# A change to a kernel

A Trainium2 kernel in raw Bass. Each change is traced through the code before it is run; then its result is given, and at the end why.

## The inputs

From the reference program:

~~~python
D_MODEL = 1024
BATCH = 1
SEQ = 256
DEPTH = 2
CHUNK = 64
N_META = 16
A_HEADS = 8
A_HEAD_DIM = 64
A_WIDTH = A_HEADS * A_HEAD_DIM
W_LORA = 64
A_LORA = 64
G_LORA = 128
A_IN = 3 * A_WIDTH + W_LORA + A_LORA + G_LORA
A_SPLITS = [A_WIDTH, 2 * A_WIDTH, 3 * A_WIDTH, 3 * A_WIDTH + W_LORA, 3 * A_WIDTH + W_LORA + A_LORA]
LNX_EPS = 64e-5
B_WIDTH = 512
CONV_WIDTH = 31
C_WIDTH = 512
POOL_WINDOWS = (2, 4, 8, 16)
C_GROUPS = len(POOL_WINDOWS)
C_GROUP_DIM = C_WIDTH // C_GROUPS
N_BRANCH = 3
IN_WIDTH = A_IN + 2 * B_WIDTH + C_WIDTH + N_BRANCH * D_MODEL
IN_SPLITS = [A_IN, A_IN + 2 * B_WIDTH, A_IN + 2 * B_WIDTH + C_WIDTH]
D_FF = 2816
N_EXPERTS = 8
TOP_K = 2
MOE_BLOCK = 256
N_DENSE = (DEPTH + 1) // 2
N_MOE = DEPTH // 2
RMS_EPS = 1e-6
LN_EPS = 1e-5
kernel_name = 'hybrid_stream_encoder_block'
~~~

The reference program's inputs, by name, type and shape:

~~~text
x: float32 [1, 256, 1024]
meta_tokens: float32 [16, 1024]
mix_norm_g: float32 [2, 1024]
w_in: float32 [2, 1024, 6400]
gate_b: float32 [2, 3072]
a_mu: float32 [2, 1792]
a_w0: float32 [2, 512]
a_w2: float32 [2, 64, 512]
a_a0: float32 [2, 512]
a_a2: float32 [2, 64, 512]
a_g2: float32 [2, 128, 512]
a_kk: float32 [2, 512]
a_ka: float32 [2, 512]
a_rk: float32 [2, 8, 64]
a_lnx_w: float32 [2, 512]
a_lnx_b: float32 [2, 512]
b_conv_w: float32 [2, 31, 1, 512]
b_conv_b: float32 [2, 512]
b_ln_g: float32 [2, 512]
b_ln_b: float32 [2, 512]
c_pool_w: float32 [2, 4, 128, 128]
c_scale: float32 [2, 512]
proj_a: float32 [2, 512, 1024]
proj_b: float32 [2, 512, 1024]
proj_c: float32 [2, 512, 1024]
w_out: float32 [2, 1024, 1024]
ffn_norm_g: float32 [2, 1024]
ffn_gate: float32 [1, 1024, 2816]
ffn_up: float32 [1, 1024, 2816]
ffn_down: float32 [1, 2816, 1024]
router_w: float32 [1, 1024, 8]
router_b: float32 [1, 8]
exp_gate: float32 [1, 8, 1024, 2816]
exp_up: float32 [1, 8, 1024, 2816]
exp_down: float32 [1, 8, 2816, 1024]
final_norm_g: float32 [1024]
~~~

## The kernel

This version passes the check below. Parts that the changes do not touch are left out, as marked.

~~~python
from contextlib import ExitStack
import numpy as np
import concourse.bass as bass
from concourse import mybir
F32 = mybir.dt.float32
U8 = mybir.dt.uint8
I32 = mybir.dt.int32
ALU = mybir.AluOpType
ACT = mybir.ActivationFunctionType
AX_X = mybir.AxisListType.X
P = 128
D = 1024
KD = D // P
SEQ = 256
META = 16
T = META + SEQ
DEPTH = 2
HD = 64
NPAIR = 4
AW = NPAIR * P
A_TILES, C_TILES, B_TILES = 14, 4, 8
A_IN = A_TILES * P
TAPS = 31
PADC = 16
F = 2816
FT = F // P
E = 8
SLOTS = 128
PASSES = SEQ // SLOTS
CHUNKS = [(0, META)] + [(META + i * HD, HD) for i in range(SEQ // HD)]
NCH = len(CHUNKS)
RMS_EPS, LN_EPS, LNX_EPS = 1e-6, 1e-5, 64e-5
DECAY = float(np.exp(-0.5))
COLS = dict(gate_b=(0, 24), w0=(24, 4), a0=(28, 4), mix_g=(32, 8), mu=(40, 14), kk=(54, 4), ka=(58, 4), rk=(62, 4),
            lnx_w=(66, 4), lnx_b=(70, 4), conv_b=(74, 4), b_g=(78, 4), b_b=(82, 4), c_scale=(86, 4), ffn_g=(90, 8))
NPAR = 98
CF = dict(ident=(0, 128), head_mean=(128, 128), d_mean=(256, 128), c_mean=(384, 128), strict64=(512, 128),
          incl64=(640, 64), strict16=(704, 32), incl16=(736, 16), inv_win=(752, 64), before=(816, 128),
          ones=(944, 128), slot=(1072, 128), eps=(1200, 3))
NCF = 1203
CU_SCAN = 0
CU_64 = T * NPAIR
CU_16 = CU_64 + 6 * 2 * 128
NCU = CU_16 + 4 * 2 * 32
ARENA = 37632
RING = 11
UNIT = 1024
Z_ORDER = [12, 13, 4, 5, 6, 7, 0, 1, 2, 3, 8, 9, 10, 11] + [22, 23, 24, 25] + list(range(14, 22))
W_IN_UNITS = 26
MIX_UNITS = W_IN_UNITS + 3 * 4 * 3 + 8
FFN_UNITS = 11 * 4 + FT
MOE_UNIT0 = 2 * MIX_UNITS + FFN_UNITS
assert FFN_UNITS % RING == 0
def constants():
    f = np.zeros((P, NCF), np.float32)
    u = np.zeros((P, NCU), np.float32)
    def put(name, a):
        f[:a.shape[0], CF[name][0]:CF[name][0] + a.shape[1]] = a
# ... lines 59 to 75 left out
    put("inv_win", np.tile(np.concatenate([1.0 / np.minimum(np.arange(1, 17), 2 << j) for j in range(4)])[None], (P, 1)))
    put("before", i[:, None] < i[None])
    put("ones", np.ones((P, P)))
    put("slot", np.tile(i[None], (P, 1)))
    put("eps", np.tile(np.array([RMS_EPS, LN_EPS, LNX_EPS])[None], (P, 1)))
    starts = np.ones(T)
    starts[[o for o, _ in CHUNKS]] = 0
    u[:, CU_SCAN:CU_SCAN + NPAIR * T] = np.tile(starts, NPAIR)[None]
    return f, u
def build(nc, x, meta, w_in, lora, g2, pool_w, params, conv_w, proj_a, proj_b, proj_c, w_out,
          ffn_gate, ffn_up, ffn_down, router_w, router_b, exp_gate, exp_up, exp_down, final_g, const_f, const_u, out):
    ctx = ExitStack()
    with ctx:
        def sb(name, cols, dt=F32):
            return ctx.enter_context(nc.sbuf_tensor(name, [P, cols], dt))
        def sem(name):
            return ctx.enter_context(nc.semaphore(name))
        ps = ctx.enter_context(nc.psum_tensor("ps", [P, 8, 512], F32))
        ring = sb("ring", RING * UNIT)
# ... lines 95 to 103 left out
        rout_w = sb("rout_w", KD * E)
        rout_b = sb("rout_b", E)
        arena = sb("arena", ARENA)
        at = [0]
        def take(n):
            v = arena[:, at[0]:at[0] + n]
            at[0] += n
            return v
        hT = take(KD * T).rearrange("p (k t) -> p k t", k=KD)
        nT = take(KD * T).rearrange("p (k t) -> p k t", k=KD)
        mixer_at = at[0]
        merged_flat = take(KD * T)
        merged = merged_flat.rearrange("p (k t) -> p k t", k=KD)
        sq = merged
        pool1 = merged_flat[:, 0:4 * (T + PADC)].rearrange("p (j t) -> p j t", j=4)
        pool2 = merged_flat[:, 4 * (T + PADC):7 * (T + PADC)].rearrange("p (j t) -> p j t", j=3)
        stage = arena[:, at[0]:at[0] + NCU]
        za = take(A_TILES * (T + 1)).rearrange("p (j t) -> p j t", j=A_TILES)
        zr, zk, zv = (za[:, 4 * i:4 * i + 4, 1:T + 1] for i in range(3))
        yA, bonus = zr, zk
        chunk_at = at[0]
        region = take(2 * 4608)
        tmp = [region[:, i * NPAIR * T:(i + 1) * NPAIR * T] for i in range(7)]
        tm = [t.rearrange("p (j t) -> p j t", j=NPAIR) for t in tmp]
        xt = region[:, 0:3 * D].rearrange("p (i d) -> p i d", i=3)
        bd_a, bd_b, bd_k, bd_v, pair_ar = (take(2 * NPAIR * T) for _ in range(5))
        zc = take(NPAIR * (T + PADC)).rearrange("p (j t) -> p j t", j=NPAIR)
        glu = take(NPAIR * (T + TAPS - 1)).rearrange("p (j t) -> p j t", j=NPAIR)
        yB_flat = take(NPAIR * T)
        yB = yB_flat.rearrange("p (j t) -> p j t", j=NPAIR)
        yC = take(NPAIR * T).rearrange("p (j t) -> p j t", j=NPAIR)
        th2 = take(2 * T).rearrange("p (j t) -> p j t", j=2)
        state = take(NPAIR * P).rearrange("p (j v) -> p j v", j=NPAIR)
        chunk_decay = take(NCH * NPAIR).rearrange("p (c j) -> p c j", c=NCH)
        nrm = take(T)
        mixer_end = at[0]
        def cb(b, slot, w, rows, n=1):
            o = b * 4608 + slot * 512
            return region[0:rows, o:o + 4 * w].rearrange("p (j c) -> p j c", j=NPAIR)
        at[0] = mixer_at + KD * T
        hid_flat = take(FT * T)
        hid = hid_flat.rearrange("p (f t) -> p f t", f=FT)
        hid_e = hid_flat[:, 0:FT * SLOTS].rearrange("p (f s) -> p f s", f=FT)
        fth = take(4 * T).rearrange("p (r t) -> p r t", r=4)
        ftm = take(2 * T).rearrange("p (r t) -> p r t", r=2)
        ntok = take(2 * D).rearrange("p (i d) -> p i d", i=2)
        hres = take(2 * D).rearrange("p (i d) -> p i d", i=2)
        xe_flat = take(KD * SLOTS)
        xe = xe_flat.rearrange("p (k s) -> p k s", k=KD)
        ye = take(D)
        pick = take(2 * SLOTS).rearrange("p (i s) -> p i s", i=2)
        pickw = take(2 * SLOTS).rearrange("p (i s) -> p i s", i=2)
        pickT = take(2 * P)
        lg, eq1, eq2, first1, first2, cnt1, lg2, gw, sel, pos0, pos1 = (
            take(2 * E).rearrange("p (i e) -> p i e", i=2) for _ in range(11))
        mx = take(2 * 6).rearrange("p (i c) -> p i c", c=6)
        count_f = take(E)
        count_i = take(E)
        fg = take(D)
        ssq = take(4)
        assert at[0] <= mixer_end, (at[0], mixer_end)
        def c_(name, rows=P):
            return cf[0:rows, CF[name][0]:CF[name][0] + CF[name][1]]
        def p_(l, name, j=None):
            o, w = COLS[name]
            o += l * NPAR
            return par[:, o:o + w] if j is None else par[:, o + j:o + j + 1]
        def wide(ap, n):
            return ap.unsqueeze(2).broadcast_to([ap.shape[0], ap.shape[1], n])
        def block(buf, rows, j, o, n):
            return buf[0:rows, j * 2 * T + 2 * o:j * 2 * T + 2 * o + 2 * n]
        def halves(buf, part, h, o, n, chunks):
            v = buf[part, :].rearrange("p (j c) -> p j c", j=NPAIR)[:, :, 2 * o:2 * o + 2 * n * chunks]
            return v.rearrange("p j (c h n) -> p j c h n", h=2, n=n)[:, :, :, h]
        def cols(v, part, o, n, chunks):
            return v[part, :, o:o + n * chunks].rearrange("p j (c n) -> p j c n", n=n)
        ALLP, LOW, HIGH = slice(0, P), slice(0, HD), slice(HD, P)
        SPANS = [(0, META, 1), (META, HD, NCH - 1)]
# ... lines 182 to 186 left out
        ring_used = sem("ring_used")
# ... lines 188 to 207 left out
        w_prod, w_dve, w_act = sem("w_prod"), sem("w_dve"), sem("w_act")
# ... lines 209 to 218 left out
        hu_ready, hu_gate, hu_taken = sem("hu_ready"), sem("hu_gate"), sem("hu_taken")
        down_ready, down_taken = sem("down_ready"), sem("down_taken")
        tr_ready, tr_taken, res_taken = sem("tr_ready"), sem("tr_taken"), sem("res_taken")
        logit_ready, gap_ready, gap_exp = sem("logit_ready"), sem("gap_ready"), sem("gap_exp")
        sel_ready, pos_ready, route_done = sem("sel_ready"), sem("pos_ready"), sem("route_done")
        pick_ready, gather_ready, gather_taken = sem("pick_ready"), sem("gather_ready"), sem("gather_taken")
        moe_step = sem("moe_step")
        y_ready, y_taken = sem("y_ready"), sem("y_taken")
        scat_ready, scat_taken = sem("scat_ready"), sem("scat_taken")
        fin_sq, fin_done, out_sent = sem("fin_sq"), sem("fin_done"), sem("out_sent")
        CONST_DMAS = 4
        def c0_of(l):
            return 0 if l < DEPTH - 1 else META
        def levels(n):
            return 5 if n == HD else 3
        GROUPS = [[0, 1], [2, 3], [4]]
# ... lines 235 to 253 left out
        ORDER = wkv_schedule()
        prod_at = {key: i + 1 for i, key in enumerate(ORDER)}
        def taker(g):
            return "act" if g in ("TB", "TK", "TV", "TN", "R", "U", "Y") or g[0] == "W" else "dve"
# ... lines 258 to 261 left out
        def wkv_count(l, c, g):
            return l * len(ORDER) + prod_at[(c, g)]
        def taken(eng, l, c, g):
            if taker(g) == "act":
                eng.wait_ge(w_act, l * len(act_at) + act_at[(c, g)])
            else:
                eng.wait_ge(w_dve, l * len(dve_at) + dve_at[(c, g)])
        BANK = {"M1": 0, "M2": 1, "TB": 2, "TK": 3, "TV": 0, "TN": 1, "W": 2, "P": 3, "Q": 0, "R": 1, "U": 2, "Y": 3, "S": 0}
        def kind_of(g):
            return g[0] if g[0] in "WPQ" else g
        def before_in_bank(c, g):
            seq = [k for k in ORDER if k[0] % 2 == c % 2]
            for k in reversed(seq[:seq.index((c, g))]):
                if BANK[kind_of(k[1])] == BANK[kind_of(g)]:
                    return k
            return None
        def mr(b, which, rows):
            at_ = b * 4608 + S_MR * 512 + which * 256
            return region[0:rows, at_:at_ + 2 * rows].rearrange("p (j c) -> p j c", j=NPAIR)
        S_W, S_NT, S_X, S_XT, S_MAK, S_MR, S_V, S_B, S_K = range(9)
        blk = ctx.enter_context(nc.Block())
        @blk.sync
        def _(sp):
            def slot(u):
                return ring[:, (u % RING) * UNIT:(u % RING + 1) * UNIT]
            def unit(u, shape, src, n=0):
                if not isinstance(n, int) or u >= RING:
                    sp.wait_ge(ring_used, u - RING + 1 + n * FFN_UNITS)
                dst = slot(u) if shape is None else slot(u).rearrange("p (k c) -> p k c", k=shape)
                sp.dma_start(dst, src).then_inc(ring_in[u % RING], 16)
            def columns(u, w, c, n=0):
                v = w.rearrange("(k p) c -> p k c", p=P)
                for h in range(2):
                    unit(u + h, 4, v[:, 4 * h:4 * h + 4, c:c + 256], n)
            def swiglu_units(u, wg, wu, wd, n=0):
                for g in range(FT // 2):
                    columns(u, wg, 256 * g, n)
                    columns(u + 2, wu, 256 * g, n)
                    u += 4
                for ft in range(FT):
                    unit(u, None, wd[ft * P:(ft + 1) * P, :], n)
                    u += 1
# ... lines 304 to 318 left out
                    u += FFN_UNITS
            assert u == MOE_UNIT0
            wg, wu, wd = (w.rearrange("a e r c -> (a e) r c") for w in (exp_gate, exp_up, exp_down))
            with sp.Fori(0, E) as e:
                swiglu_units(MOE_UNIT0, *(w[bass.ds(e, 1)].rearrange("a r c -> (a r) c") for w in (wg, wu, wd)), n=e)
            sp.wait_ge(route_done, 1)
            with sp.register("passes") as passes:
                sp.reg_mov(passes, E)
                for q in range(1, PASSES):
                    with sp.Fori(0, E) as e:
                        count = sp.value_load(count_i[0:1, bass.ds(e, 1)].bitcast(I32))
                        with sp.If(count > q * SLOTS):
                            n = sp.snap(passes)
                            swiglu_units(MOE_UNIT0, *(w[bass.ds(e, 1)].rearrange("a r c -> (a r) c") for w in (wg, wu, wd)), n=n)
                            sp.reg_add(passes, passes, 1)
            sp.wait_ge(fin_done, 2)
            for i in range(2):
                sp.dma_start(out[0, i * P:(i + 1) * P, :], ntok[:, i, :]).then_inc(out_sent, 16)
            sp.wait_ge(out_sent, 32)
        @blk.gpsimd
        def _(pool):
# ... lines 340 to 348 left out
            def small(l):
                pool.dma_start(lora_w[:, :], lora[l]).then_inc(small_in, 16)
                pool.dma_start(g2_w[:, :], g2[l]).then_inc(small_in, 16)
                pool.dma_start(pool_wt[:, :].rearrange("p (j d) -> p j d", j=NPAIR),
                               pool_w[l].rearrange("j c d -> c j d")).then_inc(small_in, 16)
# ... lines 354 to 380 left out
        def _(pe):
# ... lines 382 to 384 left out
            def open_unit(u, n=0):
                if isinstance(n, int):
                    pe.wait_ge(ring_in[u % RING], 16 * (u // RING + 1))
                else:
                    pe.wait_ge(ring_in[u % RING], 16 * (u // RING + 1) + n * (16 * (FFN_UNITS // RING)))
                first_of_unit[0] = u > 0
                return ring[:, (u % RING) * UNIT:(u % RING + 1) * UNIT]
            def mmu(*a, **k):
                ins = mm(*a, **k)
                if first_of_unit[0]:
                    ins.then_inc(ring_used, 1)
                first_of_unit[0] = False
                return ins
            def column_pair(u, outs, rhs, n=0):
                for h in range(2):
                    w = open_unit(u + h, n).rearrange("p (k c) -> p k c", k=4)
                    for i, o in enumerate(outs):
                        for k in range(4):
                            last = mmu(o, w[:, k, i * P:(i + 1) * P], rhs(4 * h + k),
                                       start=(h == 0 and k == 0), stop=(h == 1 and k == 3))
                        if h == 1:
                            yield i, last
            def ssq(m, c0):
                pe.wait_ge(sq_done, m + 1)
                for k in range(KD):
                    last = mm(ps[:, 7, 0:T - c0], c_("d_mean"), sq[:, k, c0:T], start=(k == 0), stop=(k == KD - 1))
                last.then_inc(ssq_ready, 1)
# ... lines 412 to 420 left out
            for l in range(DEPTH):
# ... lines 422 to 466 left out
                for c, g in ORDER:
# ... lines 468 to 475 left out
                    X, XT, NT, W = (cb(b, s, rows, rows) for s in (S_X, S_XT, S_NT, S_W))
                    V, B_, K_ = (cb(b, s, P, rows) for s in (S_V, S_B, S_K))
                    MAK = cb(b, S_MAK, rows, rows)
                    MRB, MRK = mr(b, 0, rows), mr(b, 1, rows)
# ... lines 480 to 513 left out
                            last = nc.tensor.transpose(bank[0:rows, j * rows:(j + 1) * rows], W[:, j, :], c_("ident", rows)[:, 0:rows])
# ... lines 515 to 592 left out
                if l == 0:
                    for g in range(FT // 2):
                        b4 = 4 * (g % 2)
                        if g >= 2:
                            pe.wait_ge(hu_taken, 2 * (g - 1))
                        for t, last in column_pair(u, [ps[:, b4, 0:T], ps[:, b4 + 1, 0:T]], lambda k: nT[:, k, :]):
                            pass
                        for t, last in column_pair(u + 2, [ps[:, b4 + 2, 0:T], ps[:, b4 + 3, 0:T]], lambda k: nT[:, k, :]):
                            last.then_inc(hu_ready, 1)
                        u += 4
                    pe.wait_ge(hu_taken, FT)
                    for ft in range(FT):
                        w = open_unit(u)
# ... lines 606 to 609 left out
            N = SEQ
            for i, src in enumerate((nT, hT)):
                for tt in range(2):
                    for h in range(2):
                        for k in range(4):
                            last = nc.tensor.transpose(ps[:, 4 * i + 2 * tt + h, k * P:(k + 1) * P],
                                                       src[:, 4 * h + k, META + tt * P:META + (tt + 1) * P], ident)
                        last.then_inc(tr_ready, 1)
            pe.wait_ge(moe_in, 48)
            pe.wait_ge(tr_taken, 4)
            pe.wait_ge(res_taken, 4)
            for tt in range(2):
                for k in range(KD):
                    last = mm(ps[:, 0, tt * E:(tt + 1) * E], nT[:, k, META + tt * P:META + (tt + 1) * P],
                              rout_w[:, k * E:(k + 1) * E], start=(k == 0), stop=(k == KD - 1))
            last.then_inc(logit_ready, 1)
            pe.wait_ge(sel_ready, 1)
            mm(ps[:, 1, 0:E], c_("before"), sel[:, 0, :], start=True, stop=True)
            mm(ps[:, 1, E:2 * E], c_("ones"), sel[:, 0, :], start=True, stop=False)
            mm(ps[:, 1, E:2 * E], c_("before"), sel[:, 1, :], start=False, stop=True)
            mm(ps[:, 1, 2 * E:3 * E], c_("ones"), sel[:, 0, :], start=True, stop=False)
            mm(ps[:, 1, 2 * E:3 * E], c_("ones"), sel[:, 1, :], start=False, stop=True).then_inc(pos_ready, 1)
            pe.wait_ge(route_done, 1)
            def expert_pass(n):
                pe.wait_ge(pick_ready, n * 1 + 1)
                for tt in range(2):
                    last = nc.tensor.transpose(ps[:, 6, tt * P:(tt + 1) * P], pickw[:, tt, :], ident)
                last.then_inc(gather_ready, 1)
                for h in range(2):
                    for k in range(4):
                        for tt in range(2):
                            last = mm(ps[:, 4 + h, k * P:(k + 1) * P], ntok[:, tt, (4 * h + k) * P:(4 * h + k + 1) * P],
                                      pick[:, tt, :], start=(tt == 0), stop=(tt == 1))
                    last.then_inc(gather_ready, 1)
                pe.wait_ge(gather_taken, n * 3 + 3)
                u = MOE_UNIT0
                for g in range(FT // 2):
                    b2 = 2 * (g % 2)
                    if g >= 2:
                        pe.wait_ge(hu_taken, n * FT + FT + 2 * (g - 1))
                    for t, last in column_pair(u, [ps[:, b2, 0:SLOTS], ps[:, b2 + 1, 0:SLOTS]], lambda k: xe[:, k, :], n):
                        pass
                    for t, last in column_pair(u + 2, [ps[:, b2, SLOTS:2 * SLOTS], ps[:, b2 + 1, SLOTS:2 * SLOTS]], lambda k: xe[:, k, :], n):
                        last.then_inc(hu_ready, 1)
                    u += 4
                for ft in range(FT):
                    if ft in (0, FT - 2):
                        pe.wait_ge(hu_taken, n * FT + FT + (FT - 2 if ft == 0 else FT))
                    w = open_unit(u, n)
                    for h in range(2):
                        last = mmu(ps[:, 6 + h, :], hid_e[:, ft, :], w[:, h * 512:(h + 1) * 512], start=(ft == 0), stop=(ft == FT - 1))
                    u += 1
                last.then_inc(y_ready, 1)
                pe.wait_ge(y_taken, n * 2 + 2)
                for tt in range(2):
                    for h in range(2):
                        mm(ps[:, 4 + 2 * tt + h, :], pickT[:, tt * P:(tt + 1) * P], ye[:, h * 512:(h + 1) * 512],
                           start=True, stop=True).then_inc(scat_ready, 1)
                pe.wait_ge(scat_taken, n * 4 + 4)
            with pe.Fori(0, E) as e:
                expert_pass(e)
# ... lines 671 to 679 left out
        def _(act):
# ... lines 681 to 684 left out
            act.dma_start(cf[:, :], const_f).then_inc(const_in, 16)
            act.dma_start(par[:, :].rearrange("p (l c) -> p l c", l=DEPTH), params.rearrange("l p c -> p l c")).then_inc(const_in, 16)
            act.dma_start(stage, const_u).then_inc(const_in, 16)
            act.dma_start(taps[:, :].rearrange("p (l c) -> p l c", l=DEPTH), conv_w.rearrange("l p c -> p l c")).then_inc(const_in, 16)
            def squares(m, c0):
                act.wait_ge(h_ready, m + 1)
                af(sq[:, :, c0:T], hT[:, :, c0:T], ACT.Square).then_inc(sq_done, 1)
                act.wait_ge(ssq_ready, m + 1)
                af(nrm[:, c0:T], ps[:, 7, 0:T - c0], ACT.Sqrt, bias=eps(0)).then_inc(root_done, 1)
            def eps(i):
                return c_("eps")[:, i:i + 1]
            act.wait_ge(const_in, 16 * CONST_DMAS)
            for l in range(DEPTH):
# ... lines 698 to 764 left out
                for i in range(24):
# ... lines 766 to 777 left out
                    j = 8 * b + i % 8
                    af(th2[:, i % 2, c0:T], ps[:, 2 * (i % 2) + 1, 0:T - c0], ACT.Tanh, scale=0.5, bias=half[:, j:j + 1]).then_inc(gate_done, 1)
                squares(2 * l + 1, c0)
                if l == 0:
                    for ft in range(FT):
                        act.wait_ge(hu_ready, ft + 1)
                        if ft >= 4:
                            act.wait_ge(hu_taken, ft - 3)
                        af(fth[:, ft % 4, :], ps[:, 4 * (ft // 2 % 2) + ft % 2, 0:T], ACT.Tanh, scale=0.5).then_inc(hu_gate, 1)
            for i in range(4):
                act.wait_ge(tr_ready, i + 1)
                af(ntok[:, i // 2, i % 2 * 512:(i % 2 + 1) * 512], ps[:, i, :], ACT.Copy).then_inc(tr_taken, 1)
            act.wait_ge(gap_ready, 1)
            af(mx[:, :, 3], mx[:, :, 2], ACT.Exp).then_inc(gap_exp, 1)
            act.wait_ge(route_done, 1)
            def expert_pass(n):
                act.wait_ge(gather_ready, n * 3 + 1)
                af(pickT, ps[:, 6, 0:2 * P], ACT.Copy).then_inc(gather_taken, 1)
                for h in range(2):
                    act.wait_ge(gather_ready, n * 3 + 2 + h)
                    af(xe[:, 4 * h:4 * h + 4, :], ps[:, 4 + h, :].rearrange("p (k s) -> p k s", k=4), ACT.Copy).then_inc(gather_taken, 1)
                for ft in range(FT):
                    act.wait_ge(hu_ready, n * FT + FT + ft + 1)
                    act.wait_ge(hu_taken, n * FT + FT + ft - 3)
                    af(fth[:, ft % 4, 0:SLOTS], ps[:, 2 * (ft // 2 % 2) + ft % 2, 0:SLOTS], ACT.Tanh, scale=0.5).then_inc(hu_gate, 1)
                act.wait_ge(y_ready, n + 1)
                for h in range(2):
                    af(ye[:, h * 512:(h + 1) * 512], ps[:, 6 + h, :], ACT.Copy).then_inc(y_taken, 1)
            with act.Fori(0, E) as e:
                expert_pass(e)
            with act.register("passes") as passes:
                act.reg_mov(passes, E)
                for q in range(1, PASSES):
                    with act.Fori(0, E) as e:
                        count = act.value_load(count_i[0:1, bass.ds(e, 1)].bitcast(I32))
                        with act.If(count > q * SLOTS):
                            expert_pass(act.snap(passes))
                            act.reg_add(passes, passes, 1)
                act.wait_ge(scat_taken, act.snap(passes) * 4)
            for i in range(2):
                af(xe_flat, hres[:, i, :], ACT.Square, accum_out=ssq[:, i:i + 1]).then_inc(fin_sq, 1)
                act.wait_ge(fin_sq, i + 1)
            for i in range(2):
                af(ssq[:, i:i + 1], ssq[:, i:i + 1], ACT.Sqrt, scale=1.0 / D, bias=eps(0)).then_inc(root_done, 1)
        @blk.vector
        def _(dve):
# ... lines 824 to 827 left out
            def mark(semaphore):
                counts[semaphore.name] = counts.get(semaphore.name, 0) + 1
                latest[:] = [semaphore, counts[semaphore.name]]
            def settle():
                dve.wait_ge(*latest)
            def op(ins):
                steps[0] += 1
                ins.then_inc(dve_step, 1)
                mark(dve_step)
                return steps[0]
            def link(ins):
                dve.wait_ge(dve_step, op(ins))
            def norm(m, g, l, c0):
                dve.wait_ge(root_done, 5 * l + (1 if m % 2 == 0 else 5))
                settle()
                link(v.reciprocal(nrm[:, c0:T], nrm[:, c0:T]))
                settle()
                for k in range(KD):
                    v.scalar_tensor_tensor(nT[:, k, c0:T], hT[:, k, c0:T], p_(l, g, k), nrm[:, c0:T], ALU.mult, ALU.mult).then_inc(n_ready, 1)
                    mark(n_ready)
# ... lines 848 to 856 left out
            for l in range(DEPTH):
# ... lines 858 to 865 left out
                def mix(tiles, scratch):
                    a, n = tiles[0], len(tiles)
                    settle()
                    link(v.tensor_tensor(scratch[:, 0:n, :], za[:, a:a + n, 0:T], za[:, a:a + n, 1:T + 1], ALU.subtract))
                    settle()
                    for i, j in enumerate(tiles):
                        last = v.scalar_tensor_tensor(za[:, j, 1:T + 1], scratch[:, i, :], p_(l, "mu", j), za[:, j, 1:T + 1], ALU.mult, ALU.add)
                        if j != tiles[-1]:
                            op(last)
                    return last
# ... lines 876 to 904 left out
                W_ = T + PADC
# ... lines 906 to 1142 left out
            def first_max(src, m, eq, first):
                settle()
                link(v.tensor_reduce(m, src, AX_X, ALU.max))
                settle()
                link(v.tensor_tensor(eq, src, both(m), ALU.is_equal))
                settle()
                for i in range(2):
                    last = op(v.tensor_tensor_scan(cnt1[:, i, :], c_("ones")[:, 0:E], eq[:, i, :], 0.0, ALU.mult, ALU.add))
                dve.wait_ge(dve_step, last)
                settle()
                link(v.scalar_tensor_tensor(first, cnt1, 1.0, eq, ALU.is_equal, ALU.mult))
# ... lines 1154 to 1191 left out
            def expert_pass(e, n, pos):
                for tt in range(2):
                    v.tensor_scalar(pick[:, tt, :], c_("slot"), pos[:, tt, bass.ds(e, 1)], None, ALU.is_equal)
                for tt in range(2):
                    last = v.tensor_scalar(pickw[:, tt, :], c_("slot"), pos[:, tt, bass.ds(e, 1)], gw[:, tt, bass.ds(e, 1)], ALU.is_equal, ALU.mult)
                last.then_inc(pick_ready, 1)
                for ft in range(FT):
                    b2 = 2 * (ft // 2 % 2) + ft % 2
                    dve.wait_ge(hu_gate, n * FT + FT + ft + 1)
                    dve.wait_ge(hu_taken, n * FT + FT + ft)
                    v.scalar_tensor_tensor(ftm[:, ft % 2, 0:SLOTS], fth[:, ft % 4, 0:SLOTS], 1.0, ps[:, b2, 0:SLOTS], ALU.add, ALU.mult).then_inc(moe_step, 1)
                    dve.wait_ge(moe_step, n * FT + ft + 1)
                    v.scalar_tensor_tensor(hid_e[:, ft, :], ftm[:, ft % 2, 0:SLOTS], 0.5, ps[:, b2, SLOTS:2 * SLOTS], ALU.mult, ALU.mult).then_inc(hu_taken, 1)
                for tt in range(2):
                    for h in range(2):
                        dve.wait_ge(scat_ready, n * 4 + 2 * tt + h + 1)
                        part = hres[:, tt, h * 512:(h + 1) * 512]
                        v.tensor_tensor(part, part, ps[:, 4 + 2 * tt + h, :], ALU.add).then_inc(scat_taken, 1)
                dve.wait_ge(scat_taken, n * 4 + 4)
            with dve.Fori(0, E) as e:
                expert_pass(e, e, pos0)
# ... lines 1213 to 1220 left out
            for i in range(2):
                dve.wait_ge(root_done, 5 * DEPTH + 1 + i)
                link(v.reciprocal(ssq[:, i:i + 1], ssq[:, i:i + 1]))
                v.scalar_tensor_tensor(ntok[:, i, :], hres[:, i, :], ssq[:, i:i + 1], fg, ALU.mult, ALU.mult).then_inc(fin_done, 1)
def kernel(**inputs):
    import concourse.bacc as bacc
    from concourse.bass_utils import run_bass_kernel_spmd
    a = {k: np.asarray(v) for k, v in inputs.items()}
    def channels(v):
        return np.transpose(v.reshape(DEPTH, -1, P), (0, 2, 1))
# ... lines 1231 to 1244 left out
    for name, v in arrays.items():
        given[f"in_{name}"] = np.ascontiguousarray(v)
        args.append(nc.dram_tensor(f"in_{name}", v.shape, mybir.dt.from_np(v.dtype), kind="ExternalInput").ap())
    args.append(nc.dram_tensor("out_0", (1, SEQ, D), F32, kind="ExternalOutput").ap())
# ... lines 1249 to 1252 left out
~~~

## The check

Each version is built for the chip and then run in the instruction-level simulator with its race detector on. The run must end, and the outputs must be finite and agree with the reference within bounds. A version can fail by a data race, a semaphore race, a deadlock, NaN or inf, wrong values, a read of memory that it has not written, or a refusal by the build. The simulator fills memory that was never written with NaN and refuses most reads of bytes that still belong to an earlier tile.

## Change 1, to the kernel above

~~~diff
--- before.py
+++ after.py
@@ -3,6 +3,7 @@
 import concourse.bass as bass
 from concourse import mybir
 F32 = mybir.dt.float32
+F32R = mybir.dt.float32r
 U8 = mybir.dt.uint8
 I32 = mybir.dt.int32
 ALU = mybir.AluOpType
@@ -27,6 +28,8 @@
 E = 8
 SLOTS = 128
 PASSES = SEQ // SLOTS
+FG = F // 256
+SPLITS = 3
 CHUNKS = [(0, META)] + [(META + i * HD, HD) for i in range(SEQ // HD)]
 NCH = len(CHUNKS)
 RMS_EPS, LN_EPS, LNX_EPS = 1e-6, 1e-5, 64e-5
@@ -42,8 +45,10 @@
 CU_64 = T * NPAIR
 CU_16 = CU_64 + 6 * 2 * 128
 NCU = CU_16 + 4 * 2 * 32
-ARENA = 37632
-RING = 11
+ARENA = 33088
+RING = 6
+ERING = 22
+EARLY = 8
 UNIT = 1024
 Z_ORDER = [12, 13, 4, 5, 6, 7, 0, 1, 2, 3, 8, 9, 10, 11] + [22, 23, 24, 25] + list(range(14, 22))
 W_IN_UNITS = 26
@@ -104,6 +109,7 @@
         rout_w = sb("rout_w", KD * E)
         rout_b = sb("rout_b", E)
         arena = sb("arena", ARENA)
+        split = sb("split", SPLITS * 2 * UNIT + 2 * KD * SLOTS + 2 * 2 * 256, F32R)
         at = [0]
         def take(n):
             v = arena[:, at[0]:at[0] + n]
@@ -112,11 +118,6 @@
         hT = take(KD * T).rearrange("p (k t) -> p k t", k=KD)
         nT = take(KD * T).rearrange("p (k t) -> p k t", k=KD)
         mixer_at = at[0]
-        merged_flat = take(KD * T)
-        merged = merged_flat.rearrange("p (k t) -> p k t", k=KD)
-        sq = merged
-        pool1 = merged_flat[:, 0:4 * (T + PADC)].rearrange("p (j t) -> p j t", j=4)
-        pool2 = merged_flat[:, 4 * (T + PADC):7 * (T + PADC)].rearrange("p (j t) -> p j t", j=3)
         stage = arena[:, at[0]:at[0] + NCU]
         za = take(A_TILES * (T + 1)).rearrange("p (j t) -> p j t", j=A_TILES)
         zr, zk, zv = (za[:, 4 * i:4 * i + 4, 1:T + 1] for i in range(3))
@@ -125,13 +126,17 @@
         region = take(2 * 4608)
         tmp = [region[:, i * NPAIR * T:(i + 1) * NPAIR * T] for i in range(7)]
         tm = [t.rearrange("p (j t) -> p j t", j=NPAIR) for t in tmp]
+        merged = region[:, 5 * NPAIR * T:7 * NPAIR * T].rearrange("p (k t) -> p k t", k=KD)
         xt = region[:, 0:3 * D].rearrange("p (i d) -> p i d", i=3)
         bd_a, bd_b, bd_k, bd_v, pair_ar = (take(2 * NPAIR * T) for _ in range(5))
+        sq = pair_ar.rearrange("p (k t) -> p k t", k=KD)
+        pool1 = pair_ar[:, 0:4 * (T + PADC)].rearrange("p (j t) -> p j t", j=4)
+        pool2 = pair_ar[:, 4 * (T + PADC):7 * (T + PADC)].rearrange("p (j t) -> p j t", j=3)
         zc = take(NPAIR * (T + PADC)).rearrange("p (j t) -> p j t", j=NPAIR)
         glu = take(NPAIR * (T + TAPS - 1)).rearrange("p (j t) -> p j t", j=NPAIR)
         yB_flat = take(NPAIR * T)
         yB = yB_flat.rearrange("p (j t) -> p j t", j=NPAIR)
-        yC = take(NPAIR * T).rearrange("p (j t) -> p j t", j=NPAIR)
+        yC = zc[:, :, PADC:]
         th2 = take(2 * T).rearrange("p (j t) -> p j t", j=2)
         state = take(NPAIR * P).rearrange("p (j v) -> p j v", j=NPAIR)
         chunk_decay = take(NCH * NPAIR).rearrange("p (c j) -> p c j", c=NCH)
@@ -140,16 +145,27 @@
         def cb(b, slot, w, rows, n=1):
             o = b * 4608 + slot * 512
             return region[0:rows, o:o + 4 * w].rearrange("p (j c) -> p j c", j=NPAIR)
-        at[0] = mixer_at + KD * T
+        at[0] = mixer_at
         hid_flat = take(FT * T)
         hid = hid_flat.rearrange("p (f t) -> p f t", f=FT)
-        hid_e = hid_flat[:, 0:FT * SLOTS].rearrange("p (f s) -> p f s", f=FT)
         fth = take(4 * T).rearrange("p (r t) -> p r t", r=4)
         ftm = take(2 * T).rearrange("p (r t) -> p r t", r=2)
+        assert at[0] <= mixer_end
+        bd_at = chunk_at + 2 * 4608
+        tail_at = bd_at + 5 * 2 * NPAIR * T
+        eslots = [arena[:, bd_at + i * UNIT:bd_at + (i + 1) * UNIT] for i in range(EARLY)]
+        eslots += [ring[:, u % RING * UNIT:(u % RING + 1) * UNIT] for u in range(MOE_UNIT0, MOE_UNIT0 + RING)]
+        for i in range(2 * KD * T // UNIT):
+            eslots.append(arena[:, i * UNIT:(i + 1) * UNIT])
+        for i in range((mixer_end - tail_at) // UNIT):
+            eslots.append(arena[:, tail_at + i * UNIT:tail_at + (i + 1) * UNIT])
+        assert EARLY * UNIT <= 4 * 2 * NPAIR * T and len(eslots) >= ERING, len(eslots)
+        at[0] = mixer_at
+        hid_t = take(F)
+        eth = take(2 * 256).rearrange("p (r c) -> p r c", r=2)
+        etm = take(2 * 256).rearrange("p (r c) -> p r c", r=2)
         ntok = take(2 * D).rearrange("p (i d) -> p i d", i=2)
         hres = take(2 * D).rearrange("p (i d) -> p i d", i=2)
-        xe_flat = take(KD * SLOTS)
-        xe = xe_flat.rearrange("p (k s) -> p k s", k=KD)
         ye = take(D)
         pick = take(2 * SLOTS).rearrange("p (i s) -> p i s", i=2)
         pickw = take(2 * SLOTS).rearrange("p (i s) -> p i s", i=2)
@@ -157,11 +173,18 @@
         lg, eq1, eq2, first1, first2, cnt1, lg2, gw, sel, pos0, pos1 = (
             take(2 * E).rearrange("p (i e) -> p i e", i=2) for _ in range(11))
         mx = take(2 * 6).rearrange("p (i c) -> p i c", c=6)
-        count_f = take(E)
         count_i = take(E)
         fg = take(D)
         ssq = take(4)
-        assert at[0] <= mixer_end, (at[0], mixer_end)
+        assert at[0] <= bd_at, (at[0], bd_at)
+        if len(eslots) < ERING:
+            eslots.append(arena[:, at[0]:at[0] + UNIT])
+        def parts(o, n, buffers):
+            return [[split[:, o + (2 * b + i) * n:o + (2 * b + i + 1) * n] for i in range(2)] for b in range(buffers)]
+        wsplit = parts(0, UNIT, SPLITS)
+        xe_s = parts(SPLITS * 2 * UNIT, KD * SLOTS, 1)[0]
+        hid_s = parts(SPLITS * 2 * UNIT + 2 * KD * SLOTS, 256, 2)
+        YBANK = {(0, 0): 4, (1, 0): 5, (0, 1): 2, (1, 1): 3}
         def c_(name, rows=P):
             return cf[0:rows, CF[name][0]:CF[name][0] + CF[name][1]]
         def p_(l, name, j=None):
@@ -223,6 +246,12 @@
         sel_ready, pos_ready, route_done = sem("sel_ready"), sem("pos_ready"), sem("route_done")
         pick_ready, gather_ready, gather_taken = sem("pick_ready"), sem("gather_ready"), sem("gather_taken")
         moe_step = sem("moe_step")
+        ering_in = [sem(f"ering_in{i}") for i in range(ERING)]
+        w_hi = sem("w_hi")
+        split_used = sem("split_used")
+        egate_tanh, ehid_done = sem("egate_tanh"), sem("ehid_done")
+        ehid_tr, ehid_hi, ehid_lo = sem("ehid_tr"), sem("ehid_hi"), sem("ehid_lo")
+        xe_lo_done = sem("xe_lo_done")
         y_ready, y_taken = sem("y_ready"), sem("y_taken")
         scat_ready, scat_taken = sem("scat_ready"), sem("scat_taken")
         fin_sq, fin_done, out_sent = sem("fin_sq"), sem("fin_done"), sem("out_sent")
@@ -319,8 +348,32 @@
                     u += FFN_UNITS
             assert u == MOE_UNIT0
             wg, wu, wd = (w.rearrange("a e r c -> (a e) r c") for w in (exp_gate, exp_up, exp_down))
-            with sp.Fori(0, E) as e:
-                swiglu_units(MOE_UNIT0, *(w[bass.ds(e, 1)].rearrange("a r c -> (a r) c") for w in (wg, wu, wd)), n=e)
+            def expert_units(e, n, first, last):
+                g_, u_, d_ = (w[bass.ds(e, 1)].rearrange("a r c -> (a r) c") for w in (wg, wu, wd))
+                gv, uv = (w.rearrange("(k p) c -> p k c", p=P) for w in (g_, u_))
+                for i in range(first, last):
+                    if not isinstance(n, int) or i >= ERING:
+                        sp.wait_ge(ring_used, MOE_UNIT0 + i - ERING + 1 + n * FFN_UNITS)
+                    elif i < EARLY:
+                        sp.wait_ge(w_prod, DEPTH * len(ORDER))
+                    elif i < EARLY + RING:
+                        sp.wait_ge(ring_used, MOE_UNIT0 + (i - EARLY) - RING + 1)
+                    else:
+                        sp.wait_ge(tr_ready, 8)
+                        sp.wait_ge(logit_ready, 1)
+                    dst = eslots[i % ERING]
+                    if i < 4 * FG:
+                        g, r_ = divmod(i, 4)
+                        v, h = ((gv, uv)[r_ // 2], r_ % 2)
+                        sp.dma_start(dst.rearrange("p (k c) -> p k c", k=4), v[:, 4 * h:4 * h + 4, 256 * g:256 * g + 256]).then_inc(ering_in[i % ERING], 16)
+                    else:
+                        ft = i - 4 * FG
+                        sp.dma_start(dst, d_[ft * P:(ft + 1) * P, :]).then_inc(ering_in[i % ERING], 16)
+            expert_units(0, 0, 0, ERING)
+            with sp.Fori(0, E - 1) as e:
+                expert_units(e, e, ERING, FFN_UNITS)
+                expert_units(e + 1, e + 1, 0, ERING)
+            expert_units(E - 1, E - 1, ERING, FFN_UNITS)
             sp.wait_ge(route_done, 1)
             with sp.register("passes") as passes:
                 sp.reg_mov(passes, E)
@@ -328,8 +381,7 @@
                     with sp.Fori(0, E) as e:
                         count = sp.value_load(count_i[0:1, bass.ds(e, 1)].bitcast(I32))
                         with sp.If(count > q * SLOTS):
-                            n = sp.snap(passes)
-                            swiglu_units(MOE_UNIT0, *(w[bass.ds(e, 1)].rearrange("a r c -> (a r) c") for w in (wg, wu, wd)), n=n)
+                            expert_units(e, sp.snap(passes), 0, FFN_UNITS)
                             sp.reg_add(passes, passes, 1)
             sp.wait_ge(fin_done, 2)
             for i in range(2):
@@ -614,6 +666,10 @@
                         for k in range(4):
                             last = nc.tensor.transpose(ps[:, 4 * i + 2 * tt + h, k * P:(k + 1) * P],
                                                        src[:, 4 * h + k, META + tt * P:META + (tt + 1) * P], ident)
+                            if (i, tt, h, k) == (0, 0, 0, 0):
+                                last.then_inc(ring_used, 1)
+                            if (i, tt, h, k) == (0, 0, 0, 1):
+                                last.then_inc(split_used, SPLITS)
                         last.then_inc(tr_ready, 1)
             pe.wait_ge(moe_in, 48)
             pe.wait_ge(tr_taken, 4)
@@ -631,7 +687,7 @@
             mm(ps[:, 1, 2 * E:3 * E], c_("ones"), sel[:, 1, :], start=False, stop=True).then_inc(pos_ready, 1)
             pe.wait_ge(route_done, 1)
             def expert_pass(n):
-                pe.wait_ge(pick_ready, n * 1 + 1)
+                pe.wait_ge(pick_ready, n + 1)
                 for tt in range(2):
                     last = nc.tensor.transpose(ps[:, 6, tt * P:(tt + 1) * P], pickw[:, tt, :], ident)
                 last.then_inc(gather_ready, 1)
@@ -641,29 +697,53 @@
                             last = mm(ps[:, 4 + h, k * P:(k + 1) * P], ntok[:, tt, (4 * h + k) * P:(4 * h + k + 1) * P],
                                       pick[:, tt, :], start=(tt == 0), stop=(tt == 1))
                     last.then_inc(gather_ready, 1)
-                pe.wait_ge(gather_taken, n * 3 + 3)
-                u = MOE_UNIT0
-                for g in range(FT // 2):
-                    b2 = 2 * (g % 2)
-                    if g >= 2:
-                        pe.wait_ge(hu_taken, n * FT + FT + 2 * (g - 1))
-                    for t, last in column_pair(u, [ps[:, b2, 0:SLOTS], ps[:, b2 + 1, 0:SLOTS]], lambda k: xe[:, k, :], n):
-                        pass
-                    for t, last in column_pair(u + 2, [ps[:, b2, SLOTS:2 * SLOTS], ps[:, b2 + 1, SLOTS:2 * SLOTS]], lambda k: xe[:, k, :], n):
-                        last.then_inc(hu_ready, 1)
-                    u += 4
+                xh, xl = xe_s
+                def split_unit(i):
+                    pe.wait_ge(ring_used, n * FFN_UNITS + MOE_UNIT0 + i + 1)
+                    return wsplit[i % SPLITS]
+                def hid_transpose(d):
+                    pe.wait_ge(ehid_done, n * FG + d + 1)
+                    if d >= 2:
+                        pe.wait_ge(ehid_lo, n * FG + d - 1)
+                    for t in range(2):
+                        last = nc.tensor.transpose(ps[:, 2 + d % 2, t * P:(t + 1) * P], hid_t[:, (2 * d + t) * P:(2 * d + t + 1) * P], ident)
+                    last.then_inc(ehid_tr, 1)
+                for i in range(4 * FG):
+                    g, (m, h) = i // 4, divmod(i % 4, 2)
+                    if i == 4 * (FG - 1):
+                        hid_transpose(0)
+                    if i % 4 == 0 and g >= 2:
+                        pe.wait_ge(ehid_done, n * FG + g - 1)
+                    wh, wl = split_unit(i)
+                    if i < 2:
+                        pe.wait_ge(xe_lo_done, n * 2 + 1 + h)
+                    dst = ps[:, g % 2, m * 256:(m + 1) * 256]
+                    for k in range(4):
+                        x_, c = slice((4 * h + k) * SLOTS, (4 * h + k + 1) * SLOTS), slice(k * 256, (k + 1) * 256)
+                        mm(dst, xh[:, x_], wh[:, c], start=(h == 0 and k == 0), stop=False)
+                        mm(dst, xh[:, x_], wl[:, c], start=False, stop=False)
+                        last = mm(dst, xl[:, x_], wh[:, c], start=False, stop=(h == 1 and k == 3))
+                    last.then_inc(split_used, 1)
                 for ft in range(FT):
-                    if ft in (0, FT - 2):
-                        pe.wait_ge(hu_taken, n * FT + FT + (FT - 2 if ft == 0 else FT))
-                    w = open_unit(u, n)
+                    d = ft // 2
+                    if ft % 2 == 0:
+                        if d + 1 < FG:
+                            hid_transpose(d + 1)
+                        pe.wait_ge(ehid_lo, n * FG + d + 1)
+                    if ft == 0:
+                        pe.wait_ge(gather_taken, n * 3 + 1)
+                    wh, wl = split_unit(4 * FG + ft)
+                    hh, hl = (v[:, ft % 2 * P:(ft % 2 + 1) * P] for v in hid_s[d % 2])
                     for h in range(2):
-                        last = mmu(ps[:, 6 + h, :], hid_e[:, ft, :], w[:, h * 512:(h + 1) * 512], start=(ft == 0), stop=(ft == FT - 1))
-                    u += 1
-                last.then_inc(y_ready, 1)
-                pe.wait_ge(y_taken, n * 2 + 2)
-                for tt in range(2):
-                    for h in range(2):
-                        mm(ps[:, 4 + 2 * tt + h, :], pickT[:, tt * P:(tt + 1) * P], ye[:, h * 512:(h + 1) * 512],
+                        c = slice(h * 512, (h + 1) * 512)
+                        mm(ps[:, 6 + h, :], hh, wh[:, c], start=(ft == 0), stop=False)
+                        mm(ps[:, 6 + h, :], hh, wl[:, c], start=False, stop=False)
+                        last = mm(ps[:, 6 + h, :], hl, wh[:, c], start=False, stop=(ft == FT - 1))
+                    last.then_inc(split_used, 1)
+                for h in range(2):
+                    pe.wait_ge(y_taken, n * 2 + h + 1)
+                    for tt in range(2):
+                        mm(ps[:, YBANK[tt, h], :], pickT[:, tt * P:(tt + 1) * P], ye[:, h * 512:(h + 1) * 512],
                            start=True, stop=True).then_inc(scat_ready, 1)
                 pe.wait_ge(scat_taken, n * 4 + 4)
             with pe.Fori(0, E) as e:
@@ -791,16 +871,26 @@
             af(mx[:, :, 3], mx[:, :, 2], ACT.Exp).then_inc(gap_exp, 1)
             act.wait_ge(route_done, 1)
             def expert_pass(n):
+                def w_round(i):
+                    act.wait_ge(split_used, n * FFN_UNITS + i + 1)
+                    act.wait_ge(ering_in[i % ERING], 16 * (i // ERING + 1) + n * (16 * (FFN_UNITS // ERING)))
+                    af(wsplit[i % SPLITS][0], eslots[i % ERING], ACT.Copy).then_inc(w_hi, 1)
+                w_round(0)
                 act.wait_ge(gather_ready, n * 3 + 1)
                 af(pickT, ps[:, 6, 0:2 * P], ACT.Copy).then_inc(gather_taken, 1)
                 for h in range(2):
                     act.wait_ge(gather_ready, n * 3 + 2 + h)
-                    af(xe[:, 4 * h:4 * h + 4, :], ps[:, 4 + h, :].rearrange("p (k s) -> p k s", k=4), ACT.Copy).then_inc(gather_taken, 1)
-                for ft in range(FT):
-                    act.wait_ge(hu_ready, n * FT + FT + ft + 1)
-                    act.wait_ge(hu_taken, n * FT + FT + ft - 3)
-                    af(fth[:, ft % 4, 0:SLOTS], ps[:, 2 * (ft // 2 % 2) + ft % 2, 0:SLOTS], ACT.Tanh, scale=0.5).then_inc(hu_gate, 1)
-                act.wait_ge(y_ready, n + 1)
+                    af(xe_s[0][:, h * 512:(h + 1) * 512], ps[:, 4 + h, :], ACT.Copy).then_inc(gather_taken, 1)
+                for i in range(1, FFN_UNITS):
+                    g, d = (i - 4) // 4, (i - (4 * FG - 2)) // 2
+                    if i % 4 == 0 and g < FG:
+                        act.wait_ge(split_used, n * FFN_UNITS + SPLITS + 4 * g + 2)
+                        af(eth[:, g % 2, :], ps[:, g % 2, 0:256], ACT.Tanh, scale=0.5).then_inc(egate_tanh, 1)
+                    w_round(i)
+                    if i >= 4 * FG - 2 and i % 2 == 0:
+                        act.wait_ge(ehid_tr, n * FG + d + 1)
+                        af(hid_s[d % 2][0], ps[:, 2 + d % 2, 0:256], ACT.Copy).then_inc(ehid_hi, 1)
+                act.wait_ge(split_used, n * FFN_UNITS + SPLITS + FFN_UNITS)
                 for h in range(2):
                     af(ye[:, h * 512:(h + 1) * 512], ps[:, 6 + h, :], ACT.Copy).then_inc(y_taken, 1)
             with act.Fori(0, E) as e:
@@ -815,7 +905,7 @@
                             act.reg_add(passes, passes, 1)
                 act.wait_ge(scat_taken, act.snap(passes) * 4)
             for i in range(2):
-                af(xe_flat, hres[:, i, :], ACT.Square, accum_out=ssq[:, i:i + 1]).then_inc(fin_sq, 1)
+                af(ye, hres[:, i, :], ACT.Square, accum_out=ssq[:, i:i + 1]).then_inc(fin_sq, 1)
                 act.wait_ge(fin_sq, i + 1)
             for i in range(2):
                 af(ssq[:, i:i + 1], ssq[:, i:i + 1], ACT.Sqrt, scale=1.0 / D, bias=eps(0)).then_inc(root_done, 1)
@@ -1195,18 +1285,34 @@
                 for tt in range(2):
                     last = v.tensor_scalar(pickw[:, tt, :], c_("slot"), pos[:, tt, bass.ds(e, 1)], gw[:, tt, bass.ds(e, 1)], ALU.is_equal, ALU.mult)
                 last.then_inc(pick_ready, 1)
-                for ft in range(FT):
-                    b2 = 2 * (ft // 2 % 2) + ft % 2
-                    dve.wait_ge(hu_gate, n * FT + FT + ft + 1)
-                    dve.wait_ge(hu_taken, n * FT + FT + ft)
-                    v.scalar_tensor_tensor(ftm[:, ft % 2, 0:SLOTS], fth[:, ft % 4, 0:SLOTS], 1.0, ps[:, b2, 0:SLOTS], ALU.add, ALU.mult).then_inc(moe_step, 1)
-                    dve.wait_ge(moe_step, n * FT + ft + 1)
-                    v.scalar_tensor_tensor(hid_e[:, ft, :], ftm[:, ft % 2, 0:SLOTS], 0.5, ps[:, b2, SLOTS:2 * SLOTS], ALU.mult, ALU.mult).then_inc(hu_taken, 1)
-                for tt in range(2):
-                    for h in range(2):
-                        dve.wait_ge(scat_ready, n * 4 + 2 * tt + h + 1)
+                def w_rest(i):
+                    hi, lo = wsplit[i % SPLITS]
+                    dve.wait_ge(w_hi, n * FFN_UNITS + i + 1)
+                    v.tensor_tensor(lo, eslots[i % ERING], hi.bitcast(F32), ALU.subtract).then_inc(ring_used, 1)
+                w_rest(0)
+                for h in range(2):
+                    dve.wait_ge(gather_taken, n * 3 + 2 + h)
+                    c = slice(h * 512, (h + 1) * 512)
+                    v.tensor_tensor(xe_s[1][:, c], ps[:, 4 + h, :], xe_s[0][:, c].bitcast(F32), ALU.subtract).then_inc(xe_lo_done, 1)
+                for i in range(1, FFN_UNITS):
+                    g, d = (i - 4) // 4, (i - (4 * FG - 2)) // 2
+                    if i % 4 == 0 and g < FG:
+                        dve.wait_ge(egate_tanh, n * FG + g + 1)
+                        v.scalar_tensor_tensor(etm[:, g % 2, :], eth[:, g % 2, :], 1.0, ps[:, g % 2, 0:256], ALU.add, ALU.mult).then_inc(moe_step, 1)
+                    if i % 4 == 2 and i >= 4 and g < FG:
+                        dve.wait_ge(moe_step, n * FG + g + 1)
+                        dve.wait_ge(split_used, n * FFN_UNITS + SPLITS + 4 * g + 4)
+                        v.scalar_tensor_tensor(hid_t[:, g * 256:(g + 1) * 256], etm[:, g % 2, :], 0.5, ps[:, g % 2, 256:512],
+                                               ALU.mult, ALU.mult).then_inc(ehid_done, 1)
+                    w_rest(i)
+                    if i >= 4 * FG - 2 and i % 2 == 0:
+                        dve.wait_ge(ehid_hi, n * FG + d + 1)
+                        v.tensor_tensor(hid_s[d % 2][1], ps[:, 2 + d % 2, 0:256], hid_s[d % 2][0].bitcast(F32), ALU.subtract).then_inc(ehid_lo, 1)
+                for h in range(2):
+                    for tt in range(2):
+                        dve.wait_ge(scat_ready, n * 4 + 2 * h + tt + 1)
                         part = hres[:, tt, h * 512:(h + 1) * 512]
-                        v.tensor_tensor(part, part, ps[:, 4 + 2 * tt + h, :], ALU.add).then_inc(scat_taken, 1)
+                        v.tensor_tensor(part, part, ps[:, YBANK[tt, h], :], ALU.add).then_inc(scat_taken, 1)
                 dve.wait_ge(scat_taken, n * 4 + 4)
             with dve.Fori(0, E) as e:
                 expert_pass(e, e, pos0)
~~~

### Trace

1. The hunks in order.
- `F32R`, `FG = 11`, `SPLITS = 3`, `ARENA = 33088`, `RING = 6`, `ERING = 22`, `EARLY = 8`: sizes.
- `split`: a new F32R buffer of 6144 + 2048 + 1024 = 9216 columns.
- `merged`, `sq`, `pool1`, `pool2` and `yC` move onto `region`, `pair_ar` and `zc`.
- FFN and expert layouts: `eslots`, `hid_t`, `eth`, `etm`; `xe` and `count_f` go.
- New semaphores: `ering_in`, `w_hi`, `split_used`, `egate_tanh`, `ehid_done`, `ehid_tr`, `ehid_hi`, `ehid_lo`, `xe_lo_done`.
- Sync: `expert_units` over 22 slots.
- PE: start increments of `ring_used` and `split_used`; a new `expert_pass` on banks 0 to 7.
- ACT: `w_round`, the tanh, the high halves; final squares go to `ye`.
- DVE: `w_rest`, the gating, the low halves, scatter through `YBANK`.

2. Space. Before: 37632 + 11·1024 = 48896 columns. After: 33088 + 6144 + 9216 = 48448. The sum shrinks. Mixer layout: hT and nT end at 4352, `za` at 8174, `region` at 17390, the five paired buffers at 28270, `zc` 29422, `glu` 30630, `yB` 31718, `th2` 32262, `state` 32774, `chunk_decay` 32794, `nrm` 33066, below 33088. The expert layout ends at 15304, below `bd_at` = 17390. Slots: 8 + 6 + 4352//1024 = 4 + 4796//1024 = 4, which is 22. Every assert holds, and 66 is a multiple of both 6 and 22.

3. Relocated mixer buffers. `merged` now lies in columns 5440 to 7616 of `region`, inside the second chunk buffer, and `pool1` lies in `pair_ar`. Does a pool or merge write meet a live chunk value? The merge, pool and `wkv_schedule` lines are left out or partly so. `fg` now sits at 14276, over `merged`, and its load's wait is left out. Uses of `count_f` in unseen lines cannot be checked either. These stay open.

4. Sync start. MIX_UNITS = 26 + 36 + 8 = 70, so MOE_UNIT0 = 206. Slots 8 to 13 wait for `ring_used` 201 to 206. The first `mmu` of each unit u > 0 increments, so unit 205's first gives 205. The added increment on the first transpose gives 206, after unit 205 is read. Slots 0 to 7 wait `sp.wait_ge(w_prod, DEPTH * len(ORDER))`. Their 8192 columns stop before `pair_ar`. Slots 14 to 21 wait for `tr_ready` 8, and 2·2·2 increments supply it, plus `logit_ready`. That covers hT and nT.

5. Slot reuse. DVE increments `ring_used` at the end of each `w_rest`, giving 206 + 66n + i + 1. Sync for unit i waits 206 + i − 21 + 66n. For n = 1, i = 0 this is 251, meaning unit 44 of pass 0 was split, and 44 % 22 = 0. `ering_in` reaches 16·(i//22 + 1) + 48n. Are PE and DVE increments of `ring_used` unordered? The second transpose gives `split_used` 3, ACT's `w_round(0)` needs it, and DVE needs `w_hi`; the chain `act.wait_ge(split_used, n * FFN_UNITS + i + 1)` orders them.

6. Split buffers. Round i reuses slot i % 3. It waits for `split_used` 66n + i + 1, that is i − 2 finished units after the initial 3, so unit i − 3 is done. PE waits in `split_unit` for the low half, which itself followed `w_hi`. `xe_lo_done` 2n + 1 + h covers both halves of xe. The `ps` reads on DVE in `expert_pass` have one PSUM input each (`eth`, `etm`, `hres` or a split half is the other, in SBUF). No fault appears here.

7. PSUM bank of a gate/up group. Gate goes to `ps[:, g % 2, 0:256]` and up to 256:512 of the same bank. The second `start` clears bits in the whole bank but not data, and the gate group is complete, so values survive. ACT's tanh waits only `SPLITS + 4 * g + 2`, so units 4g and 4g+1 are done. PE may by then be running unit 4g+2, since `w_round(4g+2)` and `w_round(4g+3)` were issued before. For g = 0, tanh at i = 4 reads bank 0 while units 2 and 3 write bank 0. The Trainium skill's PSUM page says that different engines on one bank and quadrant at once collide even at disjoint columns. The first DVE gating op has the same exposure. The old code raised `hu_ready` only after up was written. Overlap in time is likely but depends on the schedule, and whether the simulator reports by bank rather than by bytes is not shown by the printed lines.

8. Other banks. Transposed pick uses bank 6, guarded by `gather_taken` 3n + 1 before y. Hidden transposes use 2 + d % 2, with `ehid_lo` n·11 + d − 1 before reuse. Scatter uses 4, 5, then 2, 3, after the reads. These close.

9. Hidden stage trip counts. PE calls `hid_transpose(0)` at i = 40, and at even ft calls `hid_transpose(d + 1)` when `d + 1 < FG`, so d = 1 to 10. That gives 11 increments of `ehid_tr` per pass. On ACT the guard is `if i >= 4 * FG - 2 and i % 2 == 0:` with 4·11 − 2 = 42 and `for i in range(1, FFN_UNITS)`, which ends at 65. First trip: i = 42, d = 0, waits 1. Then i = 44 waits 2, after PE has finished units 42 and 43; rounds 42 and 43 are already issued, so it proceeds. Middle: i = 54, d = 6, waits 7, and PE issues transpose 6 at ft = 10, unit 54, after unit 53. That passes. i = 62, d = 10, waits 11, the last increment, issued at ft = 18 (unit 62).

10. Is there another trip? i = 64 is even and at least 42, so d = (64 − 42)//2 = 11. ACT performs `w_round(64)` and then `act.wait_ge(ehid_tr, n * FG + d + 1)`, which for n = 0 is 12. No `d < FG` guard stands on this line. PE has given 11. A twelfth can only come from `hid_transpose(0)` of the next pass.

11. Can PE get there? Unit 64 is split: DVE runs `w_rest(64)`, and PE finishes it (ft = 20, d = 10, where `d + 1 < FG` is false, so no transpose). For unit 65 PE waits `ring_used` 206 + 66. That needs `w_rest(65)`, which needs `w_hi` 66, which needs ACT's `w_round(65)`, after the blocked wait. DVE itself waits at i = 64 for `ehid_hi` 12, also behind ACT. ACT, DVE and PE wait on one another for ever, in the first expert pass, with any input values.

12. Check of the count against the constants: FT = 2816/128 = 22, FG = 11, FFN_UNITS = 44 + 22 = 66. Even i from 42 to 64 are 12 values against 11 transposes. The finding stands.

13. Weighing. The wait at i = 64 is certain on every schedule. The bank sharing in step 7 comes earlier in time but depends on timing and on how the tool counts a conflict. The hidden aliases in step 3 stay unproved. The forecast is a hang in expert pass 0, with ACT held at `ehid_tr` ≥ 12; a bank-conflict report is the main alternative.

Verdict before the run: it deadlocks (chance of passing: 3 in 100).

### Result

The version failed with a data race.

~~~text
PsumBankConflict: PSUM bank conflict (core 0): Activation READ(ps) and the earlier PE WRITE(ps) both use PSUM bank 0, partitions 0-31, and nothing orders them: the earlier instruction is PE instruction #2947 and engine Activation is only synchronized with PE instructions through #2935.
Prior Instruction I-5326 :  PE Matmult out=[dt.float32@ps_set+256:[[4096, 128], [1, 256]]] in=[dt.float32r@split_set+4864:[[9216, 128], [1, 256]], dt.float32r@split_set+7552:[[9216, 128], [1, 128]]] start_tensor_calc=False stop_tensor_calc=False tile_size=(128, 128) tile_position=(0, 0)  update:S[split_used]++1
Current Instruction I-7965 : ACT Activation wait:S[split_used]>=R[Activation_tmp_7962] out=[dt.float32@arena_set+7168:[[33088, 128], [1, 256]]] in=[dt.float32@ps_set:[[4096, 128], [1, 256]], 0, 0.5, 0] func=ActivationFunctionType.Tanh  update:S[egate_tanh]++1
~~~

## Trying a fix

Step 7 found this fault: Activation's Tanh waits only `SPLITS + 4 * g + 2`, PE #2935, while #2947, the twelfth matmul of unit 2, writes bank 0 at column 256. Tanh must wait for all four units. Steps 10 to 12 name the missing `d < FG` guard, mended too.

~~~diff
--- before.py
+++ after.py
@@ -885,8 +885,8 @@
                     g, d = (i - 4) // 4, (i - (4 * FG - 2)) // 2
                     if i % 4 == 0 and g < FG:
-                        act.wait_ge(split_used, n * FFN_UNITS + SPLITS + 4 * g + 2)
+                        act.wait_ge(split_used, n * FFN_UNITS + SPLITS + 4 * g + 4)
                         af(eth[:, g % 2, :], ps[:, g % 2, 0:256], ACT.Tanh, scale=0.5).then_inc(egate_tanh, 1)
                     w_round(i)
-                    if i >= 4 * FG - 2 and i % 2 == 0:
+                    if i >= 4 * FG - 2 and i % 2 == 0 and d < FG:
                         act.wait_ge(ehid_tr, n * FG + d + 1)
                         af(hid_s[d % 2][0], ps[:, 2 + d % 2, 0:256], ACT.Copy).then_inc(ehid_hi, 1)
@@ -1306,5 +1306,5 @@
                                                ALU.mult, ALU.mult).then_inc(ehid_done, 1)
                     w_rest(i)
-                    if i >= 4 * FG - 2 and i % 2 == 0:
+                    if i >= 4 * FG - 2 and i % 2 == 0 and d < FG:
                         dve.wait_ge(ehid_hi, n * FG + d + 1)
                         v.tensor_tensor(hid_s[d % 2][1], ps[:, 2 + d % 2, 0:256], hid_s[d % 2][0].bitcast(F32), ALU.subtract).then_inc(ehid_lo, 1)
~~~

Waiting for unit 4g+3 orders the tanh after every write to its bank, and DVE follows through `egate_tanh`. Rounds through 4g+3 are already issued, so the later wait closes no cycle. PE reuses the bank only after `ehid_done`. The two guards leave eleven hidden rounds for eleven transposes. The remaining risk is a fault in left-out lines or in code that the first failure kept from running. Chance of passing: 82 in 100.

The patched version passed the check.

The run confirms that the later wait removes the bank conflict and that the patched version ends with correct values; it was not run on a chip. The patch cures the fault. It gives up the tanh's overlap with the up matmuls of its group. By the code, giving the up half a bank of its own would have kept it. The two `d < FG` guards rest on the count, as no run tested them alone.

## Why change 1 failed

The deciding rule is the message's: accesses of two engines to one bank and the same partitions need an order. The Trainium skill's PSUM page agrees: a TensorE write and a ScalarE read of one bank and quadrant collide even at disjoint columns. It reports an error and wrong data, so a run on a chip would go wrong when they overlap.

The old kernel also packed both halves in a bank, but its ACT waited for `hu_ready`, raised only after up finished.

The trace in hindsight. Step 7 found the pair and hedged it: "Overlap in time is likely but depends on the schedule". Step 13 repeated this and ranked the i = 64 wait first as "certain on every schedule". That weighed the pair by overlap in time, while the detector reports accesses that nothing orders, whatever the timing. Step 13's forecast of a hang was therefore wrong. The tanh of g = 0 also stands at i = 4, long before i = 64, so it is met first. The bank granularity that step 7 called unshown is stated by the message, and it is the rule that step 7 had cited for the chip.

Steps 9 to 11 recount correctly, so that hang is real by the code, but no run reached it. The patched version lacks it: with `d < FG` the rounds run from i = 42 to 62, 11 trips.

To carry over. When a consumer's wait is moved earlier, to after only one of two matmul groups packed in the same PSUM bank, check that the read and the other group's writes to the same partitions of that bank are still ordered, one way or the other. Disjoint columns do not help, and an unordered pair met early outranks a certain hang met later.
